# A change to a kernel

A Trainium2 kernel in raw Bass. Each change is traced through the code before it is run; then its result is given, and at the end why.

## The inputs

From the reference program:

~~~python
D_MODEL = 1024
BATCH = 1
SEQ = 1024
DEPTH = 2
CHUNK = 64
N_A_LAYERS = DEPTH // 2
N_B_LAYERS = DEPTH - N_A_LAYERS
HEAD_DIM = 64
MEM_TOKENS = 256
MEM_HEADS = 4
MEM_WIDTH = MEM_HEADS * HEAD_DIM
MIX_WIDTH = D_MODEL
LRU_WIDTH = MIX_WIDTH - MEM_WIDTH
RG_BLOCKS = 8
RG_BLOCK_WIDTH = LRU_WIDTH // RG_BLOCKS
CONV_WIDTH = 4
RG_C = 8.0
SWA_HEADS = LRU_WIDTH // HEAD_DIM
SWA_KV_HEADS = 4
SWA_GROUP = SWA_HEADS // SWA_KV_HEADS
SWA_Q_WIDTH = SWA_HEADS * HEAD_DIM
SWA_KV_WIDTH = SWA_KV_HEADS * HEAD_DIM
WINDOW = 128
WINDOW_CHUNKS = WINDOW // CHUNK
BAND = WINDOW_CHUNKS * CHUNK
D_FF = 4 * D_MODEL
N_BUCKETS = 32
MAX_DISTANCE = 128
EPS = 1e-6
NEG_INF = -1e30
kernel_name = 'yoco_rglru_swa_sink_hybrid'
_drawn_inputs = setup_inputs
def setup_inputs(seed: int = 0) -> dict:
    key = jax.random.key(seed)
    ks = jax.random.split(key, 24)
    def nrm(k, shape, scale):
        return jax.random.normal(k, shape, jnp.float32) * scale
    u = jax.random.uniform(ks[16], (N_A_LAYERS, LRU_WIDTH), jnp.float32, minval=0.9, maxval=0.999)
    s = u ** (1.0 / RG_C)
    a_lambda = jnp.log(s) - jnp.log1p(-s)
    return {
        'x': nrm(ks[0], (BATCH, SEQ, D_MODEL), 1.0),
        'mem': nrm(ks[1], (BATCH, MEM_TOKENS, D_MODEL), 1.0),
        'mem_norm_g': 1.0 + nrm(ks[2], (D_MODEL,), 0.02),
        'mix_norm_g': 1.0 + nrm(ks[3], (DEPTH, D_MODEL), 0.02),
        'mlp_norm_g': 1.0 + nrm(ks[4], (DEPTH, D_MODEL), 0.02),
        'w_mem_kv': nrm(ks[5], (DEPTH, D_MODEL, 2 * MEM_WIDTH), D_MODEL ** -0.5),
        'w_out': nrm(ks[6], (DEPTH, MIX_WIDTH, D_MODEL), 0.5 * MIX_WIDTH ** -0.5),
        'w1': nrm(ks[7], (DEPTH, D_MODEL, D_FF), D_MODEL ** -0.5),
        'w2': nrm(ks[8], (DEPTH, D_FF, D_MODEL), 0.5 * D_FF ** -0.5),
        'a_w_in': nrm(ks[9], (N_A_LAYERS, D_MODEL, 2 * LRU_WIDTH + MEM_WIDTH), D_MODEL ** -0.5),
        'a_conv_w': nrm(ks[10], (N_A_LAYERS, CONV_WIDTH, LRU_WIDTH), CONV_WIDTH ** -0.5),
        'a_conv_b': nrm(ks[11], (N_A_LAYERS, LRU_WIDTH), 0.02),
        'a_gx_w': nrm(ks[12], (N_A_LAYERS, RG_BLOCKS, RG_BLOCK_WIDTH, RG_BLOCK_WIDTH), RG_BLOCK_WIDTH ** -0.5),
        'a_gx_b': nrm(ks[13], (N_A_LAYERS, LRU_WIDTH), 0.02),
        'a_ga_w': nrm(ks[14], (N_A_LAYERS, RG_BLOCKS, RG_BLOCK_WIDTH, RG_BLOCK_WIDTH), RG_BLOCK_WIDTH ** -0.5),
        'a_ga_b': nrm(ks[15], (N_A_LAYERS, LRU_WIDTH), 0.02),
        'a_lambda': a_lambda,
        'kv_norm_g': 1.0 + nrm(ks[17], (D_MODEL,), 0.02),
        'w_kv_shared': nrm(ks[18], (D_MODEL, 2 * SWA_KV_WIDTH), D_MODEL ** -0.5),
        'b_w_in': nrm(ks[19], (N_B_LAYERS, D_MODEL, SWA_Q_WIDTH + MEM_WIDTH), D_MODEL ** -0.5),
        'b_sinks': nrm(ks[20], (N_B_LAYERS, SWA_HEADS), 0.5),
        'rel_bias': nrm(ks[21], (N_BUCKETS, SWA_HEADS), 0.5),
        'final_norm_g': 1.0 + nrm(ks[22], (D_MODEL,), 0.02),
    }
def setup_inputs(seed=0):
    import zlib
    import numpy as np
    out = dict(_drawn_inputs(seed))
    spreads = {}
    factors = {'mem_norm_g': 8.0,
     'mix_norm_g': 8.0,
     'mlp_norm_g': 3.523,
     'a_gx_b': 8.0,
     'a_ga_b': 8.0,
     'kv_norm_g': 21.599,
     'b_sinks': 200.0,
     'final_norm_g': 22.485,
     'rel_bias': 6.147}
    for name, (base, spread) in spreads.items():
        noise = np.random.default_rng([zlib.crc32(name.encode()), seed]).standard_normal(out[name].shape)
        drawn = base * np.exp(spread * noise) if base else spread * noise
        out[name] = jnp.asarray(drawn.astype(out[name].dtype))
    for name, factor in factors.items():
        out[name] = (out[name] * factor).astype(out[name].dtype)
    return out
~~~

## The kernel

This version passes the check below. Parts that the changes do not touch are left out, as marked.

~~~python
import numpy as np
import concourse.bass as bass
from concourse import mybir
from concourse.alu_op_type import AluOpType as ALU
from contextlib import ExitStack
D, S, P, HALF = 1024, 1024, 128, 512
KT = D // P
HEAD, MEM, CHUNK = 64, 256, 64
LRU, LT = 768, 6
GB = 96
FF, GF = 4096, 4
GROUPS = FF // P // GF
EPS = 1e-6
NEG = -1e30
SCALE = HEAD ** -0.5
GELU_A, GELU_C = 0.044715, float(np.sqrt(2.0 / np.pi))
# ... lines 17 to 27 stand in the diff
NBANKS = {"mem": 1, "G": 4, "w2": 4}
UNIT, BANK, LAST = {}, {}, []
_b = 0
for _u, _key in enumerate(ORDER):
    UNIT[_key], BANK[_key] = _u, _b
# ... lines 33 to 41 stand in the diff
    for _ in range(NBANKS.get(_key[1], 2)):
# ... lines 43 to 49 stand in the diff
    ctx = ExitStack()
    with ctx:
        def sb(name, shape, dt=f32):
            return ctx.enter_context(nc.sbuf_tensor(name, shape, dt))
        def sem(name):
            return ctx.enter_context(nc.semaphore(name))
# ... lines 56 to 58 left out
        wh, wl = sb("wh", [P, 2, 1024], f32r), sb("wl", [P, 2, 1024], f32r)
        Rh, Rl = sb("Rh", [P, 4 * S], f32r), sb("Rl", [P, 4 * S], f32r)
        Q = sb("Q", [P, 8, S])
        XR = sb("XR", [P, 3 + S])
        mkh, mkl = sb("mkh", [P, 2, 512], f32r), sb("mkl", [P, 2, 512], f32r)
        mvh, mvl = sb("mvh", [P, 2, 256], f32r), sb("mvl", [P, 2, 256], f32r)
        rstd = sb("rstd", [P, S])
        tmp = sb("tmp", [P, 3, 1024])
        ident, ones = sb("ident", [P, P]), sb("ones", [P, P])
        gain = sb("gain", [P, 7, KT])
        col = sb("col", [P, 8, LT])
        sink = sb("sink", [P, 6])
        nrm = sb("nrm", [P, 5, 10])
        sp = sb("sp", [P, 8, LT])
        stat = sb("stat", [P, 4, 5, 4])
        zero = sb("zero", [P, 1])
        relsb = sb("relsb", [32, 12])
        onesb = Q[0:32, 0, 0:REL]
        toep = Q[0:12, 1, 0:REL]
# ... lines 78 to 87 stand in the diff
        raw_loaded = [sem("raw_loaded0"), sem("raw_loaded1")]
        unit_hi, unit_split = sem("unit_hi"), sem("unit_split")
        bank_done = sem("bank_done")
        emptied = [sem("emptied_vector"), sem("emptied_scalar")]
# ... lines 92 to 103 stand in the diff
        decay_tanh, decay_half, decay_sqrt, lru_done = sem("decay_tanh"), sem("decay_half"), sem("decay_sqrt"), sem("lru_done")
        gate_squared, gate_inner, gate_tanh, y_done = (
            sem(n) for n in ("gate_squared", "gate_inner", "gate_tanh", "y_done"))
        toep_done, toep_copied, toep_written, bias_loaded = (sem(n) for n in ("toep_done", "toep_copied", "toep_written", "bias_loaded"))
        kv_hi, kv_split, v2_made = sem("kv_hi"), sem("kv_split"), sem("v2_made")
        q_hi, q_split, score_done, max_ready, exp_done, denom_ready, prob_ready, turned, turned_hi, turned_split, pv_done, att_out = (
            sem(n) for n in ("q_hi", "q_split", "score_done", "max_ready", "exp_done", "denom_ready", "prob_ready", "turned",
# ... lines 111 to 116 left out
        TOK, MEMC = slice(0, 8), slice(8, 10)
        def raw32(ap):
            return ap.bitcast(f32)
# ... lines 120 to 132 left out
        MIX0, MLP0, MIX1, MLP1, FINAL = range(5)
        UPDATES = {MLP0: BANK[0, "wout", 0], MIX1: BANK[0, "w2", 28], MLP1: BANK[1, "wout", 0], FINAL: BANK[1, "w2", 28]}
        H_MIX0, H_Y0, H_MLP0, H_MIX1, H_KV, H_Y1, H_MLP1 = range(7)
        GAIN_OF = {H_MIX0: 1, H_MLP0: 3, H_MIX1: 2, H_KV: 5, H_MLP1: 4}
        H_FREE = {H_Y0: BANK[0, "wout", 0], H_MLP0: BANK[0, "w1", 0], H_MIX1: BANK[0, "w2", 28],
                  H_KV: BANK[1, "K", 0], H_Y1: BANK[1, "wout", 0], H_MLP1: BANK[1, "w1", 0]}
        @block.sync
# ... lines 140 to 146 stand in the diff
                    sync.dma_start(raw[:, s, :], wst[2 * i + s]).then_inc(raw_loaded[s], 16)
            for n in range(KT):
                sync.wait_ge(final_ready, n + 1)
                sync.dma_start(outT[:, n, :], X[:, n, :]).then_inc(out_written, 16)
            sync.wait_ge(out_written, 16 * KT)
        @block.gpsimd
        def _(pool):
            G.memset(ident[:, :], 0.0).then_inc(consts_made, 1)
            G.memset(ones[:, :], 1.0).then_inc(consts_made, 1)
            G.memset(XR[:, 0:3], 0.0).then_inc(consts_made, 1)
            G.memset(raw32(mkh[:, :, :]), 0.0).then_inc(consts_made, 1)
            G.memset(raw32(mkl[:, :, :]), 0.0).then_inc(consts_made, 1)
            G.memset(zero[:, :], 0.0).then_inc(consts_made, 1)
# ... lines 160 to 184 stand in the diff
                def query_lo(i):
                    kind, t, c = todo[i]
                    pool.wait_ge(q_hi, s0 + i + 1)
                    qs = query_at(kind, i)
                    if kind == "mem":
                        last = G.tensor_tensor(Hl[:, qs:qs + P], Q[:, 6 + t, c * P:c * P + P], raw32(Hh[:, qs:qs + P]), ALU.subtract)
                    else:
                        for a in range(2):
# ... lines 193 to 195 left out
                            last = G.tensor_tensor(lo, Q[ps, t, c * 256:c * 256 + 256].rearrange("p (j t) -> p j t", j=4), raw32(hi), ALU.subtract)
# ... lines 197 to 204 left out
                for i in range(len(todo)):
                    normalise(i)
                    if i + 4 < len(todo):
                        if todo[i + 4][0] == "swa":
                            pool.wait_ge(prob_ready, s0 + i + 1)
                        query_lo(i + 4)
                        if todo[i + 4][0] == "swa":
# ... lines 212 to 225 stand in the diff
                    G.memset(raw32(Hl[:, QB:QB + 2048]), 0.0).then_inc(zeros_made, 1)
                    split_static(uw, uw + 2)
                attention(layer)
                split_static(uw + 2, u0 + 8)
                with pool.Fori(1, GROUPS) as g:
                    for i in range(8):
                        used = 24 * g + b0 + ([-4, 0, 2, 4, 6, 8, 12, 16][i])
                        split(i % 2, 64 * g + 16 * ((u0 + i) // 2 + 1), 8 * g + (u0 + i + 1), used)
                done = u0 + 8 * GROUPS
        @block.tensor
        def _(pe):
            def passes(out, lh, ll, rh, rl, first, last):
                T.matmul(out, lh, rh, start=first, stop=False)
                T.matmul(out, lh, rl, start=False, stop=False)
                return T.matmul(out, ll, rh, start=False, stop=last)
            def bank_free(b):
                if b >= 4:
                    a, n = EMPTIED[b - 4]
                    pe.wait_ge(emptied[a], n)
            def norm_sums(n):
                pe.wait_ge(sq_added, 16 * n + 16)
                for j in range(KT):
                    last = T.matmul(bank[4][:, j:j + 1], tmp[:, 2, j * P:(j + 1) * P], ones[:, 0:1], start=True, stop=True)
                last.then_inc(colsum_done, 1)
            def norm_spread(n):
                pe.wait_ge(diag_ready, n + 1)
# ... lines 252 to 265 stand in the diff
                    if k == 0:
                        if h == 1 and between is not None:
                            between()
                        emptied_of(h)
                    if h_version is not None and h == 0:
                        pe.wait_ge(h_ready, 8 * h_version + k + 1)
                    ls = slice(k * P, k * P + P)
# ... lines 273 to 276 left out
            def unit_static(layer, kind, i, h_version=None, between=None):
                u, b = UNIT[layer, kind, i], BANK[layer, kind, i]
                pe.wait_ge(unit_split, u + 1)
                unit_from_h(u % 2, b, h_version, h_version is not None, lambda h: bank_free(b + h), between)
            def units_loop(layer, kind, i0, n):
# ... lines 282 to 284 left out
                with pe.Fori(0, n // 2) as i:
                    for s in range(2):
                        pe.wait_ge(unit_split, 2 * i + (u + s + 1))
                        unit_from_h(s, b + 2 * s, None, False, lambda h, s=s: pe.wait_ge(emptied[0], 4 * i + (e + 2 * s + h)))
            def memory_k(layer, i):
                pe.wait_ge(mem_ready, layer + 1)
                u, b = UNIT[layer, "mem", i], BANK[layer, "mem", i]
                pe.wait_ge(unit_split, u + 1)
                bank_free(b)
                for k in range(KT):
                    ls, rs = slice(k * P, k * P + P), slice(MEMR[layer] + k * MEM, MEMR[layer] + k * MEM + MEM)
# ... lines 296 to 309 stand in the diff
                    b = BANK[layer, "V", 0] + t // 2
                    if t % 2 == 0:
                        bank_free(b)
                    for k in range(KT):
                        ls, rs = hb(k, t * P, P), slice(k % 4 * 256, k % 4 * 256 + 256)
                        last = passes(bank[b % 4][:, t % 2 * 256:t % 2 * 256 + 256], Hh[:, ls], Hl[:, ls],
# ... lines 316 to 318 left out
            def gates(j):
                u, b, ks = UNIT[0, "G", j], BANK[0, "G", j], GATE_K[j % 3]
                pe.wait_ge(unit_split, u + 1)
                pe.wait_ge(conv_split, 2 * (j - j % 3 + ks[-1]) + 2)
                for h in range(2):
                    for which in range(2):
                        bb = b + 2 * h + which
                        bank_free(bb)
                        for n, k in enumerate(ks):
                            ls, rs = slice((which * len(ks) + n) * P, (which * len(ks) + n + 1) * P), hb(k, h * HALF, HALF)
                            last = passes(bank[bb % 4][:, :], wh[:, u % 2, ls], wl[:, u % 2, ls], Rh[:, rs], Rl[:, rs],
                                          n == 0, n == len(ks) - 1)
                        last.then_inc(bank_done, 1)
# ... lines 332 to 398 left out
            def mlp(layer):
                u0, b0 = UNIT[layer, "w1", 0], BANK[layer, "w1", 0]
                e0 = EMPTIED[b0 - 4][1]
                def group(g, first):
# ... lines 403 to 409 left out
                    for v in range(4):
                        pe.wait_ge(unit_split, 8 * g + (u0 + 4 + v + 1))
                        for n in range(2):
                            for h in range(2):
                                c = 8 + 4 * v + 2 * n + h
                                pe.wait_ge(emptied[0], 24 * g + (e0 + c))
                                for f in range(GF):
                                    if v == 0 and n == 0:
                                        pe.wait_ge(hid_split, 8 * g + (64 * layer + 2 * f + h + 1))
                                    ls, rs = slice((n * GF + f) * P, (n * GF + f + 1) * P), slice(f * S + h * HALF, f * S + h * HALF + HALF)
                                    last = passes(bank[(b0 + c) % 4][:, :], wh[:, v % 2, ls], wl[:, v % 2, ls],
                                                  Rh[:, rs], Rl[:, rs], f == 0, f == GF - 1)
                                last.then_inc(bank_done, 1)
# ... lines 423 to 447 stand in the diff
            units_loop(0, "wout", 2, 6)
# ... lines 449 to 465 stand in the diff
            attention(1)
            unit_static(1, "wout", 0, H_Y1)
            unit_static(1, "wout", 1)
            units_loop(1, "wout", 2, 6)
            mlp(1)
            norm_sums(FINAL)
            norm_spread(FINAL)
        @block.scalar
        def _(act):
            own = [0]
            def link(ins):
# ... lines 477 to 494 stand in the diff
                    n = 16 * version + i
                    if version == MIX0:
                        act.wait_ge(x_loaded[i // 2], 16)
                    else:
                        act.wait_ge(emptied[0], EMPTIED[UPDATES[version] + i][1])
# ... lines 500 to 506 left out
            def h_version(v, norm):
                if v in H_FREE:
                    act.wait_ge(bank_done, H_FREE[v])
                if norm == MIX0:
                    for k in range(KT):
                        squares(MIX0, (2 * k, 2 * k + 1))
                        h_hi_tiles(v, (k,))
                else:
                    h_hi_tiles(v, range(2))
                    if norm is not None:
                        squares(norm, (14, 15))
                    h_hi_tiles(v, range(2, KT))
                if norm is not None:
                    norm_std(norm)
# ... lines 521 to 539 left out
            def attention(layer):
# ... lines 541 to 583 left out
                for i in range(len(todo)):
# ... lines 585 to 589 left out
                    if layer and i in (4, 5):
                        a = i - 4
                        act.wait_ge(kv_split, 8)
                        src = slice(2 * S + a * 256, 2 * S + a * 256 + 7 * 256)
                        A.activation(Hh[64 * a:64 * a + 64, V2:V2 + 7 * 256], raw32(Rh[64 - 64 * a:128 - 64 * a, src]), ACT.Copy).then_inc(v2_made, 1)
            def mlp(layer):
                b0 = BANK[layer, "w1", 0]
                e0 = EMPTIED[b0 - 1][1]
                def group(g):
                    for i in range(2 * GF):
                        s = slice(i % 2 * HALF, i % 2 * HALF + HALF)
                        act.wait_ge(emptied[0], 24 * g + (e0 + i + 1))
                        if i < 2:
                            act.wait_ge(bank_done, 24 * g + b0)
                        else:
                            act.wait_ge(hid_split, 8 * g + (64 * layer + i - 1))
                        A.activation(tmp[:, 1, s], tmp[:, 0, s], ACT.Square).then_inc(relu_squared, 1)
                        act.wait_ge(relu_squared, 8 * g + (64 * layer + i + 1))
                        A.activation(Rh[:, (i // 2) * S + i % 2 * HALF:(i // 2) * S + i % 2 * HALF + HALF], tmp[:, 1, s],
# ... lines 609 to 622 stand in the diff
            pending = None
            for kind, j in A_ORDER:
                if kind == "mem":
                    memory_kv_hi(0, (j,))
                if kind == "xr":
# ... lines 628 to 648 left out
                if kind == "G":
# ... lines 650 to 662 left out
                    A.activation(tmp[:, 2, :], tmp[:, 2, :], ACT.Exp, scale=sp[:, 5, j:j + 1], bias=sp[:, 5, j:j + 1]).then_inc(decay_tanh, 1)
                    pending = j
            attention(0)
            y_version(H_Y0)
            squares(MLP0, range(14))
            h_version(H_MLP0, MLP0)
# ... lines 669 to 676 stand in the diff
                for a, head in enumerate(pair):
                    o = head * CHUNK * REL + CHUNK - 1
                    act.dma_start(bias[64 * a:64 * a + 64, p, :], rep[o:o + CHUNK * (REL - 1)].rearrange(
                        "(i r) -> i r", r=REL - 1)[:, 0:2 * CHUNK]).then_inc(bias_loaded, 16)
            memory_kv_hi(1)
            h_version(H_KV, None)
# ... lines 683 to 694 left out
        def _(dve):
            own = [0]
            def link(ins):
                own[0] += 1
                ins.then_inc(dve_own, 1)
                dve.wait_ge(dve_own, own[0])
# ... lines 701 to 706 left out
            def diagonal(dst, c):
                w = c.stop - c.start
                return V.tensor_tensor(dst.rearrange("p (j t) -> p j t", t=P), ident[:, :].unsqueeze(1).to_broadcast([P, w, P]),
                                       nrm[:, 4, c].unsqueeze(2).to_broadcast([P, w, P]), ALU.mult)
            def norm_finish(n):
                dve.wait_ge(colsum_done, n + 1)
                V.tensor_scalar(nrm[:, 0, TOK], bank[4][:, 0:8], 1.0 / D, EPS, ALU.mult, ALU.add).then_inc(var_ready, 1)
                dve.wait_ge(std_ready, n + 1)
                newton(TOK)
                diagonal(tmp[:, 2, :], TOK).then_inc(diag_ready, 1)
# ... lines 717 to 731 stand in the diff
                last.then_inc(mem_normed, 1)
            def memory_lo(layer):
                dve.wait_ge(mem_hi, layer + 1)
                rs = slice(MEMR[layer], MEMR[layer] + 2 * S)
                V.tensor_tensor(Rl[:, rs], memraw[layer], raw32(Rh[:, rs]), ALU.subtract).then_inc(mem_ready, 1)
            def add_square(version, i):
                n = 16 * version + i
                h = i % 2
                dst, sq = tmp[:, 2, h * HALF:h * HALF + HALF], tmp[:, 1, h * HALF:h * HALF + HALF]
                dve.wait_ge(x_squared, n + 1)
                if i < 2:
                    ins = V.tensor_copy(dst, sq)
                else:
                    dve.wait_ge(sq_added, n - 1)
                    ins = V.tensor_tensor(dst, dst, sq, ALU.add)
# ... lines 747 to 752 left out
            def h_version(v, norm):
                if norm == MIX0:
                    for k in range(KT):
                        add_square(MIX0, 2 * k)
                        add_square(MIX0, 2 * k + 1)
                        h_lo_tiles(v, (k,))
                elif norm is not None:
                    h_lo_tiles(v, range(2))
                    add_square(norm, 14)
                    add_square(norm, 15)
                    h_lo_tiles(v, range(2, KT))
                else:
                    h_lo_tiles(v, range(KT))
# ... lines 766 to 769 left out
            def memory_kv_lo(layer, which):
                for i in which:
                    b = BANK[layer, "mem", i]
                    dve.wait_ge(mkv_hi, 4 * layer + i + 1)
                    if i < 2:
                        for a in range(2):
                            ps, cs = slice(64 * a, 64 * a + 64), slice(256 * a, 256 * a + 256)
                            last = V.tensor_tensor(mkl[ps, i, cs], bank[b % 4][ps, 0:MEM], raw32(mkh[ps, i, cs]), ALU.subtract)
                    else:
                        last = V.tensor_tensor(mvl[:, i - 2, :], bank[b % 4][:, 0:256], raw32(mvh[:, i - 2, :]), ALU.subtract)
                    last.then_inc(emptied[0], 1)
            def evict(layer, kind, i, h):
                b = BANK[layer, kind, i] + h
                dve.wait_ge(bank_done, b + 1)
                return bank[b % 4]
# ... lines 785 to 819 left out
            def attention(layer):
# ... lines 821 to 867 left out
                for i in range(len(todo)):
# ... lines 869 to 875 left out
                    if layer and i in (4, 5):
                        a = i - 4
                        dve.wait_ge(kv_split, 8)
                        src = slice(2 * S + a * 256, 2 * S + a * 256 + 7 * 256)
                        V.tensor_copy(Hl[64 * a:64 * a + 64, V2:V2 + 7 * 256], raw32(Rl[64 - 64 * a:128 - 64 * a, src])).then_inc(v2_made, 1)
# ... lines 881 to 908 stand in the diff
                link(V.scalar_tensor_tensor(a, a, 1.0, root, ALU.add, ALU.mult))
                V.tensor_scalar(a, a, -1.0, 1.0, ALU.mult, ALU.add).then_inc(decay_half, 1)
                link(V.scalar_tensor_tensor(th_x, th_x, 1.0, Q[:, j, :], ALU.add, ALU.mult))
                dve.wait_ge(decay_sqrt, j + 1)
# ... lines 913 to 943 stand in the diff
                        V.tensor_tensor(g, pb[:, :], rstd[:, s], ALU.mult).then_inc(emptied[0], 1)
                        dve.wait_ge(gate_squared, n + 1)
                        V.scalar_tensor_tensor(t, t, 1.0 / GELU_A, g, ALU.add, ALU.mult).then_inc(gate_inner, 1)
                        dve.wait_ge(gate_tanh, n + 1)
                        link(V.scalar_tensor_tensor(t, t, 1.0, g, ALU.add, ALU.mult))
                        dve.wait_ge(lru_done, j + 1)
                        V.scalar_tensor_tensor(Q[:, j, s], t, 0.5, Q[:, j, s], ALU.mult, ALU.mult).then_inc(y_done, 1)
# ... lines 951 to 964 left out
            def queries(kind, i, tile):
                for h in range(2):
                    s = slice(h * HALF, h * HALF + HALF)
                    pb = evict(1, kind, i, h)
                    V.tensor_tensor(Q[:, tile, s], pb[:, :], rstd[:, s], ALU.mult).then_inc(emptied[0], 1)
            for kind, i in B_ORDER[:12]:
                if kind == "mem":
# ... lines 972 to 981 stand in the diff
                if i < 8:
                    b = BANK[1, "K", 0] + i
                    t = tmp[:, 0, i % 2 * HALF:i % 2 * HALF + HALF]
                    dve.wait_ge(bank_done, b + 1)
# ... lines 986 to 1044 left out
    for layer in range(2):
# ... lines 1046 to 1059 left out
def kernel(**inputs):
# ... lines 1061 to 1063 left out
    gains = [x["mem_norm_g"], x["mix_norm_g"][0], x["mix_norm_g"][1], x["mlp_norm_g"][0], x["mlp_norm_g"][1], x["kv_norm_g"], x["final_norm_g"]]
    cols = [*x["a_conv_w"][0], x["a_conv_b"][0], x["a_gx_b"][0], x["a_ga_b"][0], x["a_lambda"][0]]
    onehot = (_buckets()[None, :] == np.arange(32)[:, None]).astype(np.float32)
    arrays = {
        "xT": x["x"][0].T.reshape(KT, P, S).transpose(1, 0, 2),
        "memT": x["mem"][0].T.reshape(KT, P, MEM).transpose(1, 0, 2).reshape(P, KT * MEM),
        "gains": np.stack([_tiles(g, KT) for g in gains], axis=1),
        "cols": np.stack([_tiles(c, LT) for c in cols], axis=1),
        "sinkc": np.repeat(x["b_sinks"][0][np.array(PAIRS)].T, CHUNK, axis=0),
        "relb": x["rel_bias"],
        "onehot": onehot,
        "wst": _units(x),
    }
    nc = bacc.Bacc("TRN2", target_bir_lowering=False, num_devices=1, dynamic_dma_scratch_size=1024)
# ... lines 1078 to 1085 stand in the diff
~~~

## The check

Each version is built for the chip and then run in the instruction-level simulator with its race detector on. The run must end, and the outputs must be finite and agree with the reference within bounds. A version can fail by a data race, a semaphore race, a deadlock, NaN or inf, wrong values, a read of memory that it has not written, or a refusal by the build. The simulator fills memory that was never written with NaN and refuses most reads of bytes that still belong to an earlier tile. The race detector takes semaphore waits and drains, with what follows from them, as order. Queue order serves between TensorE's matmuls and transposes, except in the row-tile case below; on another engine it does not order a compute instruction's write after an earlier compute instruction's read, whatever the distance. It also counts as data races, when nothing orders them, two engines on one PSUM bank and 32-partition quadrant, reads included; two matmuls from different row tiles of one tiling mode into one bank and quadrant; and two Pool instructions in which different Q7 cores both read or both write the same 16 partitions, the cores being counted from each operand's start partition. A wait on an engine's compute instruction covers its earlier compute instructions. Most reads of SBUF or PSUM bytes last written under another tensor's name are refused, padding included.

## Change 1, to the kernel above

~~~diff
--- before.py
+++ after.py
@@ -17,11 +17,11 @@
 PAIRS = [(0, 3), (1, 4), (2, 5), (6, 9), (7, 10), (8, 11)]
 GATE_K = [(0, 1), (0, 1, 2), (1, 2)]
 REL = 2 * CHUNK + CHUNK - 1
-A_ORDER = ([("xr", 0), ("xr", 1)] + [("mem", i) for i in range(4)] + [("xr", 2), ("qm", 0), ("G", 0), ("qm", 1), ("G", 1),
-           ("xr", 3), ("G", 2), ("xr", 4), ("xr", 5), ("G", 3), ("gate", 0), ("G", 4), ("gate", 1), ("G", 5)]
+A_ORDER = ([("xr", 0), ("xr", 1), ("qm", 0), ("mem", 0), ("qm", 1), ("mem", 1), ("xr", 2), ("mem", 2), ("mem", 3), ("G", 0), ("G", 1),
+            ("xr", 3), ("G", 2), ("xr", 4), ("xr", 5), ("G", 3), ("gate", 0), ("G", 4), ("gate", 1), ("G", 5)]
            + [("gate", j) for j in range(2, 6)])
-B_ORDER = ([("q", 0), ("q", 1), ("q", 2), ("q", 3), ("mem", 0), ("q", 4), ("mem", 1), ("q", 5), ("mem", 2), ("mem", 3), ("qm", 0), ("qm", 1)]
-           + [("K", 0), ("K", 1), ("V", 0), ("V", 1)])
+B_ORDER = [("q", 0), ("q", 1), ("mem", 0), ("q", 2), ("mem", 1), ("q", 3), ("mem", 2), ("mem", 3), ("q", 4), ("q", 5),
+           ("qm", 0), ("qm", 1), ("K", 0), ("K", 1), ("V", 0), ("V", 1)]
 MLP_ORDER = [x for g in range(GROUPS) for x in [("w1", 4 * g + i) for i in range(4)] + [("w2", 4 * g + i) for i in range(4)]]
 ORDER = ([(0, *x) for x in A_ORDER] + [(0, "wout", n) for n in range(8)] + [(0, *x) for x in MLP_ORDER]
          + [(1, *x) for x in B_ORDER] + [(1, "wout", n) for n in range(8)] + [(1, *x) for x in MLP_ORDER])
@@ -33,9 +33,7 @@
     _b += NBANKS.get(_key[1], 2)
     LAST.append(_b)
 NU, NB = len(ORDER), _b
-for (_l, _k, _i), _u in UNIT.items():
-    if _k == "V" and _i == 0 or _k == "mem" and _i == 2:
-        LAST[_u] = LAST[_u + 1]
+LAST[UNIT[1, "V", 0]] = LAST[UNIT[1, "V", 1]]
 EMPTIED = []
 _n = [0, 0]
 for _key in ORDER:
@@ -43,7 +41,7 @@
         _a = int(_key[1] == "G")
         _n[_a] += 1
         EMPTIED.append((_a, _n[_a]))
-def trunk(nc, xT, memT, gains, cols, sinkc, relb, onehot, wst, rep, outT):
+def trunk(nc, xT, memT, gains, cols, sinkc, relb, onehot, wst, rep, memn, outT):
     f32, f32r = mybir.dt.float32, mybir.dt.float32r
     ACT, AX = mybir.ActivationFunctionType, mybir.AxisListType
     V, A, T, G = nc.vector, nc.scalar, nc.tensor, nc.gpsimd
@@ -78,10 +76,11 @@
         rx = XR[:, 3:3 + S].rearrange("p (a t) -> p a t", a=2)
         memraw = [Q[:, 6:8, :].rearrange("p a t -> p (a t)"), tmp[:, 0:2, :].rearrange("p a t -> p (a t)")]
         MEMR = [2 * S, 0]
-        memsq = [(tmp[:, 0, :], XR[:, 3:3 + S]), (XR[:, 3:3 + S], tmp[:, 2, :])]
+        memsq, memdiag = tmp[:, 0, :], XR[:, 3:3 + S]
         bias = XR[:, 0:768].rearrange("p (a j) -> p a j", a=6)
         bank = [ctx.enter_context(nc.psum_tensor(f"bank{i}", [P, HALF], f32)) for i in range(8)]
         pS, pT, pO = [bank[i] for i in (4, 5, 0, 1)], [bank[6], bank[2]], [bank[7], bank[3]]
+        gain_loaded = sem("gain_loaded")
         consts_loaded, mem_loaded, out_written = sem("consts_loaded"), sem("mem_loaded"), sem("out_written")
         x_loaded = [sem(f"x_loaded{k}") for k in range(KT)]
         consts_made, zeros_made = sem("consts_made"), sem("zeros_made")
@@ -92,12 +91,13 @@
         dve_own, act_own = sem("dve_own"), sem("act_own")
         colsum_done, var_ready, std_ready, diag_ready, bcast_done = (
             sem(n) for n in ("colsum_done", "var_ready", "std_ready", "diag_ready", "bcast_done"))
+        mem_written = sem("mem_written")
         mem_sq, mem_ssq, mem_colsum, mem_var, mem_std, mem_diag, mem_bcast = (
             sem(n) for n in ("mem_sq", "mem_ssq", "mem_colsum", "mem_var", "mem_std", "mem_diag", "mem_bcast"))
         x_squared, sq_added = sem("x_squared"), sem("sq_added")
         h_hi, h_ready = sem("h_hi"), sem("h_ready")
         mem_normed, mem_hi, mem_ready = sem("mem_normed"), sem("mem_hi"), sem("mem_ready")
-        mkv_hi = sem("mkv_hi")
+        mkv_hi, mem_half = sem("mkv_hi"), sem("mem_half")
         lam_exp, conv_seeded, conv_ready, conv_hi, conv_split = (
             sem(n) for n in ("lam_exp", "conv_seeded", "conv_ready", "conv_hi", "conv_split"))
         sp_ready = sem("sp_ready")
@@ -140,7 +140,6 @@
         def _(sync):
             for u in range(2):
                 sync.dma_start(raw[:, u, :], wst[u]).then_inc(raw_loaded[u], 16)
-            sync.dma_start(memraw[0], memT).then_inc(mem_loaded, 16)
             with sync.Fori(1, NU // 2) as i:
                 for s in range(2):
                     sync.wait_ge(unit_split, 2 * i + s - 1)
@@ -160,25 +159,23 @@
             pool.wait_ge(consts_made, 6)
             G.affine_select(out=ident[:, :], in_=ident[:, :], compare_op=ALU.not_equal, fill=1.0, base=0,
                             pattern=[[-1, P]], channel_multiplier=1).then_inc(consts_made, 1)
-            def split(s, loaded, n, used):
+            def split(s, loaded, n, used, of=bank_done):
                 pool.wait_ge(raw_loaded[s], loaded)
                 if used is not None:
-                    pool.wait_ge(bank_done, used)
+                    pool.wait_ge(of, used)
                 G.tensor_tensor(wh[:, s, :], raw[:, s, :], zero[:, :].to_broadcast([P, 1024]), ALU.add).then_inc(unit_hi, 1)
                 pool.wait_ge(unit_hi, n)
                 G.tensor_tensor(wl[:, s, :], raw[:, s, :], raw32(wh[:, s, :]), ALU.subtract).then_inc(unit_split, 1)
-            def memory_squares(layer):
-                (one, two), mem, n = memsq[layer], memraw[layer], 4 * layer
-                pool.wait_ge(mem_loaded, 16 * layer + 16)
-                if layer:
-                    pool.wait_ge(bcast_done, MIX1 + 1)
+            def memory_squares():
+                one, two, mem = memsq, memdiag, memraw[0]
+                pool.wait_ge(mem_loaded, 16)
                 G.tensor_tensor(one, mem[:, 0:S], mem[:, 0:S], ALU.mult).then_inc(mem_sq, 1)
                 G.tensor_tensor(two, mem[:, S:2 * S], mem[:, S:2 * S], ALU.mult).then_inc(mem_sq, 1)
-                pool.wait_ge(mem_sq, n + 2)
+                pool.wait_ge(mem_sq, 2)
                 G.tensor_tensor(one, one, two, ALU.add).then_inc(mem_sq, 1)
-                pool.wait_ge(mem_sq, n + 3)
+                pool.wait_ge(mem_sq, 3)
                 G.tensor_tensor(one[:, 0:512], one[:, 0:512], one[:, 512:1024], ALU.add).then_inc(mem_sq, 1)
-                pool.wait_ge(mem_sq, n + 4)
+                pool.wait_ge(mem_sq, 4)
                 G.tensor_tensor(one[:, 0:256], one[:, 0:256], one[:, 256:512], ALU.add).then_inc(mem_ssq, 1)
             def attention(layer):
                 todo, s0 = steps(layer), STEP0[layer]
@@ -212,14 +209,17 @@
                             pool.wait_ge(q_split, s0 + i + 5)
             def split_static(u0, u1):
                 for u in range(u0, u1):
-                    split(u % 2, 16 * (u // 2 + 1), u + 1, LAST[u - 2] if u >= 2 else None)
-            done = 0
+                    if u >= 2 and ORDER[u - 2][1:] == ("mem", 2):
+                        split(u % 2, 16 * (u // 2 + 1), u + 1, ORDER[u - 2][0] + 1, mem_half)
+                    else:
+                        split(u % 2, 16 * (u // 2 + 1), u + 1, LAST[u - 2] if u >= 2 else None)
+            split_static(0, 2)
+            memory_squares()
+            done = 2
             for layer in range(2):
                 u0, b0 = UNIT[layer, "w1", 0], BANK[layer, "w1", 0]
                 uw = UNIT[layer, "wout", 0]
-                split_static(done, UNIT[layer, A_ORDER[0][0] if layer == 0 else "q", 0] + 2)
-                memory_squares(layer)
-                split_static(UNIT[layer, A_ORDER[0][0] if layer == 0 else "q", 0] + 2, uw + (2 if layer == 0 else 0))
+                split_static(done, uw + (2 if layer == 0 else 0))
                 if layer == 1:
                     pool.wait_ge(bank_done, H_FREE[H_Y1])
                     G.memset(raw32(Hh[:, QB:QB + 2048]), 0.0).then_inc(zeros_made, 1)
@@ -252,14 +252,14 @@
                 for h in range(2):
                     last = T.matmul(bank[5 + h][:, :], ones[:, :], tmp[:, 2, h * HALF:h * HALF + HALF], start=True, stop=True)
                 last.then_inc(bcast_done, 1)
-            def memory_sums(layer):
-                pe.wait_ge(mem_ssq, layer + 1)
+            def memory_sums():
+                pe.wait_ge(mem_ssq, 1)
                 for j in range(2):
-                    last = T.matmul(bank[7][:, j:j + 1], memsq[layer][0][:, j * P:(j + 1) * P], ones[:, 0:1], start=True, stop=True)
+                    last = T.matmul(bank[7][:, j:j + 1], memsq[:, j * P:(j + 1) * P], ones[:, 0:1], start=True, stop=True)
                 last.then_inc(mem_colsum, 1)
-            def memory_spread(layer):
-                pe.wait_ge(mem_diag, layer + 1)
-                T.matmul(bank[7][:, 0:MEM], ones[:, :], memsq[layer][1][:, 0:MEM], start=True, stop=True).then_inc(mem_bcast, 1)
+            def memory_spread():
+                pe.wait_ge(mem_diag, 1)
+                T.matmul(bank[7][:, 0:MEM], ones[:, :], memdiag[:, 0:MEM], start=True, stop=True).then_inc(mem_bcast, 1)
             def unit_from_h(slot, b, h_version, k_major, emptied_of, between=None):
                 order = [(k, h) for k in range(KT) for h in range(2)] if k_major else [(k, h) for h in range(2) for k in range(KT)]
                 for k, h in order:
@@ -296,14 +296,23 @@
                     last = passes(bank[b % 4][:, 0:MEM], wh[:, u % 2, ls], wl[:, u % 2, ls], Rh[:, rs], Rl[:, rs], k == 0, k == KT - 1)
                 last.then_inc(bank_done, 1)
             def memory_v(layer):
-                pe.wait_ge(unit_split, UNIT[layer, "mem", 3] + 1)
+                u = UNIT[layer, "mem", 2]
+                pe.wait_ge(unit_split, u + 1)
                 for m in range(2):
-                    b = BANK[layer, "mem", 2 + m]
-                    bank_free(b)
-                    for k in range(KT):
-                        ls, rs = slice(MEMR[layer] + k * MEM + m * P, MEMR[layer] + k * MEM + m * P + P), slice(k % 4 * 256, k % 4 * 256 + 256)
-                        last = passes(bank[b % 4][:, 0:256], Rh[:, ls], Rl[:, ls], wh[:, k // 4, rs], wl[:, k // 4, rs], k == 0, k == KT - 1)
-                    last.then_inc(bank_done, 1)
+                    bank_free(BANK[layer, "mem", 2 + m])
+                for k in range(KT):
+                    if k == 4:
+                        pe.wait_ge(unit_split, u + 2)
+                    for m in range(2):
+                        o = MEMR[layer] + k * MEM + m * P
+                        ls, rs = slice(o, o + P), slice(k % 4 * 256, k % 4 * 256 + 256)
+                        w = (u + k // 4) % 2
+                        last = passes(bank[(BANK[layer, "mem", 2] + m) % 4][:, 0:256], Rh[:, ls], Rl[:, ls],
+                                      wh[:, w, rs], wl[:, w, rs], k == 0, k == KT - 1)
+                        if k == 3 and m == 1:
+                            last.then_inc(mem_half, 1)
+                        if k == KT - 1:
+                            last.then_inc(bank_done, 1)
             def shared_v(layer):
                 pe.wait_ge(unit_split, UNIT[layer, "V", 1] + 1)
                 for t in range(KT):
@@ -423,25 +432,26 @@
                 group(0, True)
                 with pe.Fori(1, GROUPS) as g:
                     group(g, False)
-            pe.wait_ge(consts_loaded, 16 * 5)
             pe.wait_ge(consts_made, 7)
-            T.matmul(bank[7][0:12, 0:REL], relsb[:, :], onesb, start=True, stop=True).then_inc(toep_done, 1)
             unit_static(0, "xr", 0, H_MIX0)
             norm_sums(MIX0)
-            pe.wait_ge(toep_copied, 1)
-            memory_sums(0)
+            pe.wait_ge(consts_loaded, 16 * 4)
+            T.matmul(bank[4][0:12, 16:16 + REL], relsb[:, :], onesb, start=True, stop=True).then_inc(toep_done, 1)
+            memory_sums()
             def spreads():
                 norm_spread(MIX0)
-                memory_spread(0)
-            unit_static(0, "xr", 1, between=spreads)
-            memory_k(0, 0)
-            memory_k(0, 1)
-            memory_v(0)
-            for kind, i in A_ORDER[6:]:
-                if kind == "G":
-                    gates(i)
-                else:
-                    unit_static(0, kind, i)
+                memory_spread()
+            def projections(layer, order, between):
+                for n, (kind, i) in enumerate(order):
+                    if kind == "G":
+                        gates(i)
+                    elif kind != "mem":
+                        unit_static(layer, kind, i, between=between if n == 0 else None)
+                    elif i < 2:
+                        memory_k(layer, i)
+                    elif i == 2:
+                        memory_v(layer)
+            projections(0, A_ORDER[1:], spreads)
             attention(0)
             unit_static(0, "wout", 0, H_Y0)
             unit_static(0, "wout", 1)
@@ -449,17 +459,7 @@
             mlp(0)
             unit_static(1, "q", 0, H_MIX1)
             norm_sums(MIX1)
-            unit_static(1, "q", 1, between=lambda: norm_spread(MIX1))
-            unit_static(1, "q", 2)
-            memory_sums(1)
-            unit_static(1, "q", 3, between=lambda: memory_spread(1))
-            memory_k(1, 0)
-            unit_static(1, "q", 4)
-            memory_k(1, 1)
-            unit_static(1, "q", 5)
-            memory_v(1)
-            unit_static(1, "qm", 0)
-            unit_static(1, "qm", 1)
+            projections(1, B_ORDER[1:12], lambda: norm_spread(MIX1))
             unit_static(1, "K", 0, H_KV)
             unit_static(1, "K", 1)
             shared_v(1)
@@ -477,18 +477,25 @@
                 own[0] += 1
                 ins.then_inc(act_own, 1)
                 act.wait_ge(act_own, own[0])
-            for dst, src in ((gain[:, :, :], gains), (col[:, :, :], cols), (sink[:, :], sinkc), (relsb[:, :], relb), (onesb, onehot)):
-                act.dma_start(dst, src).then_inc(consts_loaded, 16)
+            act.dma_start(gain[:, :, :], gains).then_inc(gain_loaded, 16)
+            loads = [(col[:, :, :], cols), (relsb[:, :], relb), (onesb, onehot), (sink[:, :], sinkc)]
             for k in range(KT):
                 act.dma_start(X[:, k, :], xT[:, k, :]).then_inc(x_loaded[k], 16)
+                if k < 4:
+                    act.dma_start(*loads[k]).then_inc(consts_loaded, 16)
+                if k == 4:
+                    act.dma_start(memraw[0], memT).then_inc(mem_loaded, 16)
             def norm_std(n):
                 act.wait_ge(var_ready, n + 1)
                 A.activation(nrm[:, 1, TOK], nrm[:, 0, TOK], ACT.Sqrt).then_inc(std_ready, 1)
-            def memory_std(layer):
-                act.wait_ge(mem_var, layer + 1)
+            def memory_std():
+                act.wait_ge(mem_var, 1)
                 A.activation(nrm[:, 1, MEMC], nrm[:, 0, MEMC], ACT.Sqrt).then_inc(mem_std, 1)
             def memory_hi(layer):
-                act.wait_ge(mem_normed, layer + 1)
+                if layer:
+                    act.wait_ge(mem_loaded, 32)
+                else:
+                    act.wait_ge(mem_normed, 1)
                 A.activation(Rh[:, MEMR[layer]:MEMR[layer] + 2 * S], memraw[layer], ACT.Copy).then_inc(mem_hi, 1)
             def squares(version, which):
                 for i in which:
@@ -609,14 +616,16 @@
                                      ACT.Copy).then_inc(hid_hi, 1)
                 with act.Fori(0, GROUPS) as g:
                     group(g)
-            act.wait_ge(consts_loaded, 16 * 5)
+            act.wait_ge(gain_loaded, 16)
+            h_version(H_MIX0, MIX0)
+            memory_std()
+            act.wait_ge(consts_loaded, 16 * 4)
             link(A.activation(sp[:, 0, :], col[:, 7, :], ACT.Abs))
             A.activation(sp[:, 1, :], sp[:, 0, :], ACT.Exp, scale=-1.0).then_inc(lam_exp, 1)
             act.wait_ge(toep_copied, 1)
             act.dma_start(rep.rearrange("(h i r) -> h i r", h=12, i=CHUNK), toep.unsqueeze(1).to_broadcast([12, CHUNK, REL])).then_inc(toep_written, 16)
-            h_version(H_MIX0, MIX0)
-            memory_std(0)
             memory_hi(0)
+            act.dma_start(memn, memraw[0]).then_inc(mem_written, 16)
             def decay_root(j):
                 act.wait_ge(decay_half, j + 1)
                 A.activation(tmp[:, 1, :], tmp[:, 1, :], ACT.Sqrt).then_inc(decay_sqrt, 1)
@@ -669,8 +678,8 @@
             mlp(0)
             squares(MIX1, range(14))
             h_version(H_MIX1, MIX1)
-            act.dma_start(memraw[1], memT).then_inc(mem_loaded, 16)
-            memory_std(1)
+            act.wait_ge(mem_written, 16)
+            act.dma_start(memraw[1], memn).then_inc(mem_loaded, 16)
             memory_hi(1)
             act.wait_ge(toep_written, 16)
             for p, pair in enumerate(PAIRS):
@@ -717,15 +726,15 @@
                 dve.wait_ge(bcast_done, n + 1)
                 for h in range(2):
                     link(V.tensor_copy(rstd[:, h * HALF:h * HALF + HALF], bank[5 + h][:, :]))
-            def memory_stats(layer):
-                dve.wait_ge(mem_colsum, layer + 1)
+            def memory_stats():
+                dve.wait_ge(mem_colsum, 1)
                 V.tensor_scalar(nrm[:, 0, MEMC], bank[7][:, 0:2], 1.0 / D, EPS, ALU.mult, ALU.add).then_inc(mem_var, 1)
-                dve.wait_ge(mem_std, layer + 1)
+                dve.wait_ge(mem_std, 1)
                 newton(MEMC)
-                diagonal(memsq[layer][1][:, 0:MEM], MEMC).then_inc(mem_diag, 1)
-            def memory_scale(layer):
-                mem = memraw[layer]
-                dve.wait_ge(mem_bcast, layer + 1)
+                diagonal(memdiag[:, 0:MEM], MEMC).then_inc(mem_diag, 1)
+            def memory_scale():
+                mem = memraw[0]
+                dve.wait_ge(mem_bcast, 1)
                 for k in range(KT):
                     ks = slice(k * MEM, k * MEM + MEM)
                     last = V.scalar_tensor_tensor(mem[:, ks], mem[:, ks], gain[:, 0, k:k + 1], bank[7][:, 0:MEM], ALU.mult, ALU.mult)
@@ -881,28 +890,29 @@
                 turned_lo_part(len(todo) - 1)
                 take_out(len(todo) - 2)
                 take_out(len(todo) - 1)
-            dve.wait_ge(toep_done, 1)
-            V.tensor_copy(toep, bank[7][0:12, 0:REL]).then_inc(toep_copied, 1)
-            dve.wait_ge(lam_exp, 1)
-            link(V.tensor_scalar(sp[:, 0, :], sp[:, 1, :], 2.0, None, ALU.add))
-            link(V.reciprocal(sp[:, 0, :], sp[:, 0, :]))
-            link(V.tensor_tensor(sp[:, 2, :], sp[:, 1, :], sp[:, 0, :], ALU.mult))
-            link(V.tensor_tensor(sp[:, 3, :], sp[:, 2, :], sp[:, 2, :], ALU.mult))
-            link(V.memset(sp[:, 4, :], 1.0 / 17.0))
-            for d in (15, 13, 11, 9, 7, 5, 3, 1):
-                link(V.tensor_tensor(sp[:, 4, :], sp[:, 4, :], sp[:, 3, :], ALU.mult))
-                link(V.tensor_scalar(sp[:, 4, :], sp[:, 4, :], 1.0 / d, None, ALU.add))
-            link(V.tensor_tensor(sp[:, 4, :], sp[:, 4, :], sp[:, 2, :], ALU.mult))
-            link(V.tensor_scalar(sp[:, 5, :], col[:, 7, :], -1.0, 0.0, ALU.mult, ALU.max))
-            link(V.scalar_tensor_tensor(sp[:, 6, :], sp[:, 4, :], 2.0, sp[:, 5, :], ALU.mult, ALU.add))
-            link(V.tensor_scalar(sp[:, 4, :], sp[:, 6, :], 2.0, None, ALU.mult))
-            link(V.tensor_scalar(sp[:, 5, :], sp[:, 6, :], -4.0, None, ALU.mult))
-            V.tensor_scalar(col[:, 5:7, :], col[:, 5:7, :], 0.5, None, ALU.mult).then_inc(sp_ready, 1)
             h_version(H_MIX0, MIX0)
             norm_finish(MIX0)
-            memory_stats(0)
-            memory_scale(0)
+            dve.wait_ge(toep_done, 1)
+            V.tensor_copy(toep, bank[4][0:12, 16:16 + REL]).then_inc(toep_copied, 1)
+            memory_stats()
+            memory_scale()
             dve.wait_ge(toep_written, 16)
+            def decay_constants():
+                dve.wait_ge(lam_exp, 1)
+                link(V.tensor_scalar(sp[:, 0, :], sp[:, 1, :], 2.0, None, ALU.add))
+                link(V.reciprocal(sp[:, 0, :], sp[:, 0, :]))
+                link(V.tensor_tensor(sp[:, 2, :], sp[:, 1, :], sp[:, 0, :], ALU.mult))
+                link(V.tensor_tensor(sp[:, 3, :], sp[:, 2, :], sp[:, 2, :], ALU.mult))
+                link(V.memset(sp[:, 4, :], 1.0 / 17.0))
+                for d in (15, 13, 11, 9, 7, 5, 3, 1):
+                    link(V.tensor_tensor(sp[:, 4, :], sp[:, 4, :], sp[:, 3, :], ALU.mult))
+                    link(V.tensor_scalar(sp[:, 4, :], sp[:, 4, :], 1.0 / d, None, ALU.add))
+                link(V.tensor_tensor(sp[:, 4, :], sp[:, 4, :], sp[:, 2, :], ALU.mult))
+                link(V.tensor_scalar(sp[:, 5, :], col[:, 7, :], -1.0, 0.0, ALU.mult, ALU.max))
+                link(V.scalar_tensor_tensor(sp[:, 6, :], sp[:, 4, :], 2.0, sp[:, 5, :], ALU.mult, ALU.add))
+                link(V.tensor_scalar(sp[:, 4, :], sp[:, 6, :], 2.0, None, ALU.mult))
+                link(V.tensor_scalar(sp[:, 5, :], sp[:, 6, :], -4.0, None, ALU.mult))
+                V.tensor_scalar(col[:, 5:7, :], col[:, 5:7, :], 0.5, None, ALU.mult).then_inc(sp_ready, 1)
             def decay_chain(j):
                 th_x, root, a = tmp[:, 0, :], tmp[:, 1, :], tmp[:, 2, :]
                 dve.wait_ge(decay_tanh, 2 * j + 2)
@@ -913,31 +923,48 @@
                 link(V.scalar_tensor_tensor(root, a, 1.0, root, ALU.add, ALU.mult))
                 link(V.scalar_tensor_tensor(th_x, root, 0.5, th_x, ALU.mult, ALU.mult))
                 V.tensor_tensor_scan(Q[:, j, :], a, th_x, 0.0, ALU.mult, ALU.add).then_inc(lru_done, 1)
+            def conv_input(j, h):
+                pb = evict(0, "xr", j, h)
+                V.tensor_tensor(XR[:, 3 + h * HALF:3 + h * HALF + HALF], pb[:, :], rstd[:, h * HALF:h * HALF + HALF], ALU.mult).then_inc(emptied[0], 1)
+            def conv_taps(j, h):
+                s = slice(h * HALF, h * HALF + HALF)
+                dve.wait_ge(conv_seeded, 2 * j + h + 1)
+                for tap in range(3):
+                    xs = XR[:, tap + h * HALF:tap + h * HALF + HALF]
+                    ins = V.scalar_tensor_tensor(Q[:, j, s], xs, col[:, tap, j:j + 1], Q[:, j, s], ALU.mult, ALU.add)
+                    if tap < 2:
+                        link(ins)
+                ins.then_inc(conv_ready, 1)
+            def conv_lo(j, h):
+                dve.wait_ge(conv_hi, 2 * j + h + 1)
+                rs = slice((j % 3) * S + h * HALF, (j % 3) * S + h * HALF + HALF)
+                V.tensor_tensor(Rl[:, rs], Q[:, j, h * HALF:h * HALF + HALF], raw32(Rh[:, rs]), ALU.subtract).then_inc(conv_split, 1)
             pending = None
             for kind, j in A_ORDER:
                 if kind == "mem":
+                    memory_kv_lo(0, (j,))
+                    continue
+                if (kind, j) == ("G", 0):
+                    decay_constants()
+                if kind == "xr":
+                    conv_input(j, 0)
                     if j == 0:
                         memory_lo(0)
-                    memory_kv_lo(0, (j,))
+                    conv_taps(j, 0)
+                    conv_input(j, 1)
+                    conv_lo(j, 0)
+                    conv_taps(j, 1)
+                    conv_lo(j, 1)
+                    continue
                 for h in range(2):
                     s = slice(h * HALF, h * HALF + HALF)
-                    if kind in ("G", "mem"):
+                    if kind == "G":
                         continue
                     pb = evict(0, kind, j, h)
                     if kind == "qm":
+                        if j == 0 and h == 0:
+                            dve.wait_ge(mem_written, 16)
                         V.tensor_tensor(Q[:, 6 + j, s], pb[:, :], rstd[:, s], ALU.mult).then_inc(emptied[0], 1)
-                    elif kind == "xr":
-                        V.tensor_tensor(XR[:, 3 + h * HALF:3 + h * HALF + HALF], pb[:, :], rstd[:, s], ALU.mult).then_inc(emptied[0], 1)
-                        dve.wait_ge(conv_seeded, 2 * j + h + 1)
-                        for tap in range(3):
-                            xs = XR[:, tap + h * HALF:tap + h * HALF + HALF]
-                            ins = V.scalar_tensor_tensor(Q[:, j, s], xs, col[:, tap, j:j + 1], Q[:, j, s], ALU.mult, ALU.add)
-                            if tap < 2:
-                                link(ins)
-                        ins.then_inc(conv_ready, 1)
-                        dve.wait_ge(conv_hi, 2 * j + h + 1)
-                        rs = slice((j % 3) * S + h * HALF, (j % 3) * S + h * HALF + HALF)
-                        V.tensor_tensor(Rl[:, rs], Q[:, j, s], raw32(Rh[:, rs]), ALU.subtract).then_inc(conv_split, 1)
                     else:
                         n = 2 * j + h
                         g, t = rx[:, 0, :], rx[:, 1, :]
@@ -972,10 +999,7 @@
                     memory_kv_lo(1, (i,))
                 else:
                     queries(kind, i, i if kind == "q" else 6 + i)
-                if (kind, i) == ("q", 2):
-                    memory_stats(1)
-                    memory_scale(1)
-                if (kind, i) == ("q", 3):
+                if (kind, i) == ("q", 0):
                     memory_lo(1)
             h_version(H_KV, None)
             for i in range(9):
@@ -1078,8 +1102,9 @@
     f32 = mybir.dt.float32
     arrays = {k: np.ascontiguousarray(v) for k, v in arrays.items()}
     aps = {k: nc.dram_tensor(k, v.shape, f32, kind="ExternalInput").ap() for k, v in arrays.items()}
+    memn = nc.dram_tensor("memn", (P, KT * MEM), f32).ap()
     rep = nc.dram_tensor("rep", (12 * CHUNK * REL,), f32).ap()
     outT = nc.dram_tensor("outT", (P, KT, S), f32, kind="ExternalOutput").ap()
-    trunk(nc, rep=rep, outT=outT, **aps)
+    trunk(nc, rep=rep, memn=memn, outT=outT, **aps)
     r = run_bass_kernel_spmd(nc, [arrays], core_ids=[0])
     return np.ascontiguousarray(r.results[0]["outT"].transpose(1, 0, 2).reshape(D, S).T)[None]
~~~

### Trace

1. Hunks in diff order, contents only.
   - `A_ORDER` and `B_ORDER` are permuted.
   - The `LAST` merge is kept only for `V`; "mem" 2 loses it.
   - `trunk` gains `memn`.
   - `memsq` becomes `tmp[:, 0, :]` and `memdiag` becomes `XR[:, 3:3+S]`. New semaphores are `gain_loaded`, `mem_written` and `mem_half`.
   - The sync engine loses the memT load, which moves to the ACT queue.
   - Pool: `split` gets `of`, `memory_squares` runs once, and the mem 2 slot is released by `mem_half`.
   - PE: `memory_sums` and `memory_spread` run once, and `memory_v` becomes k-major over two banks. The toep matmul moves from bank 7 to `bank[4][0:12, 16:207]`, after `norm_sums(MIX0)`. `projections` replaces the explicit lists.
   - ACT: loads are reordered, the normalised memory is stored to `memn` and reloaded for layer 1.
   - DVE: memory statistics run once, the toep copy moves after `norm_finish`, `decay_constants` is delayed, the conv halves are interleaved, and `qm` waits on `mem_written`.
   - Host: a DRAM tensor `memn` is added.

2. Unit counts. New `A_ORDER`: 11 entries, then 9, then 4 gates, giving 24 (6 xr, 2 qm, 4 mem, 6 G, 6 gate). `B_ORDER`: 16 entries. The parity of the first "wout" units is unchanged. Banks in layer 0: xr0 0-1, xr1 2-3, qm0 4-5, mem0 6, qm1 7-8, mem1 9, xr2 10-11, mem2 12, mem3 13. Mem 2 is unit 7, so slot 1. `w = (u + k // 4) % 2` gives slot 1 for k = 0..3 and slot 0 for k = 4..7. That matches the splits.

3. Does the early slot release overwrite weights still in use? Unit 9 goes into slot 1 after `mem_half` reaches 1, which is set by the third matmul of k=3, m=1. PE matmuls complete in program order, so every k<4 read of slot 1 has ended. Unit 10 waits `LAST[8]`, which is 14, after both `bank_done` increments. In layer 1 the wait is for 2 and the second increment comes from that layer. PE asks for `unit_split` u+2, and Pool splits mem 3 after `LAST[6]`=12 (xr2), which PE has already issued. No cycle arises here.

4. Does `memory_v` find its banks free? `bank_free(12)` and `bank_free(13)` wait on the evictions of banks 8 (qm1) and 9 (mem1), both earlier. The two open groups lie in different banks, so one `start=True` does not clear the other's bits.

5. Memory statistics path. Pool waits `mem_loaded` 16, squares into tmp 0 and XR, and ends with `mem_ssq`. PE waits for it and writes bank 7. DVE waits `mem_colsum` before rewriting XR with the diagonal. `memory_scale` waits `mem_bcast`, and only afterwards does `conv_input(0, 0)` write XR. Each handover has a wait.

6. `memn`. `memory_hi(0)` waits `mem_normed` 1 and the store follows, so the DMA sees the scaled data. DVE waits `mem_written` 16 before writing `Q[:, 6]`. In layer 1, ACT waits `mem_written` before the reload and `mem_loaded` 32 before reading. The earlier Pool wait at 16 precedes the second load through `mem_normed`. Tmp 0 and 1 are free by then: `norm_std(MIX1)` follows `var_ready`, after DVE's last square. The name is declared on the host and written before it is read.

7. Toep hunk. The removed form wrote bank 7, and PE then executed `pe.wait_ge(toep_copied, 1)` before touching bank 7 again. The new PE order is `norm_sums(MIX0)`, whose last matmul into `bank[4][:, 7:8]` increments `colsum_done`; then `pe.wait_ge(consts_loaded, 16 * 4)`; then `T.matmul(bank[4][0:12, 16:16 + REL], ...)`. DVE in `norm_finish(MIX0)` waits `colsum_done` 1 and runs `V.tensor_scalar(nrm[:, 0, TOK], bank[4][:, 0:8], ...)`, which increments `var_ready`. Is the matmul ordered after that DVE read? `consts_loaded` comes from four ACT DMAs issued at the start with no wait on DVE. Earlier PE waits (`consts_made` 7, `unit_split`, `h_ready`, `sq_added` 16) all precede the read. `var_ready` is waited on only by ACT. PE's next wait tied to DVE's later work is `diag_ready`, inside xr1, after this matmul.

8. Could the matmul be ordered before the read instead? DVE waits `toep_done` only after `norm_finish(MIX0)`. So neither direction is ordered. Both touch bank 4, partitions 0-11, the first quadrant. Disjoint columns (0-7 against 16-206) do not help: the Trainium skill's PSUM page says a different address in the same bank and quadrant still collides, TensorE write against VectorE read included. In time they are also close, since both are released by the end of the column-sum matmul once the constants have landed.

9. Order change against `MEMR[0] = 2 * S`. Layer 0 memory sits in Rh and Rl columns 2048..4095. `conv_lo(2, 0)` writes `Rl[:, (2 % 3) * S ...]`, columns 2048..2559. Formerly all mem units preceded xr 2; now mem 2 and mem 3 follow it. DVE's printed waits before this write are `bank_done` 11 and 12, `conv_seeded` 5 and `conv_hi` 5, while `memory_v` reads `Rl[:, 2048 + k*256 + m*128 ...]` and reports at 13 and 14. The printed waits do not hold the write back. The ACT lines producing `conv_hi` are left out, and a wait for mem 3 there might cover it, so this is a second, less certain overlap, which would give a race and damaged memory values.

10. Remaining places. `conv_input(j, 1)` writes XR 515 upward while the half-0 taps read up to column 513, disjoint. `spreads` falls in xr1, and in layer 1 the lambda falls in q1, where n is 0. `memory_lo(1)` waits `mem_hi` 2, which ACT reaches without DVE's q work. `toep_copied` needs only PE, so ACT's wait on it after `memory_std` does not block. The evictions around `decay_constants` sit partly in unseen ACT lines.

11. Weighing. The bank 4 conflict rests wholly on printed lines, exists on every schedule as an unordered pair, and comes at the first norm, before any result is complete. The Rh/Rl overlap comes later and depends on a hidden wait, and it is of the same kind. A data race is the expected first failure.

Verdict before the run: it fails with a data race (chance of passing: 6 in 100).

### Result

The version failed with a data race.

~~~text
PsumBankConflict: PSUM bank conflict (core 0): DVE READ(bank4) and the earlier PE WRITE(bank4) both use PSUM bank 4, partitions 0-31, and nothing orders them: the earlier instruction is PE instruction #57 and engine DVE is only synchronized with PE instructions through #56.
Prior Instruction I-1030 :  PE Matmult wait:S[consts_loaded]>=64 out=[dt.float32@bank4_set+16:[[512, 12], [1, 191]]] in=[dt.float32@Q_set:[[8192, 32], [1, 191]], dt.float32@relsb_set:[[12, 32], [1, 12]]] start_tensor_calc=True stop_tensor_calc=True tile_size=(32, 32) tile_position=(0, 0)  update:S[toep_done]++1
Current Instruction I-8074 : DVE TensorScalarPtr wait:S[colsum_done]>=1 out=[dt.float32@nrm_set:[[50, 128], [1, 8]]] in=[dt.float32@bank4_set:[[512, 128], [1, 8]], 0.0009765625, 0.000001] op0=AluOpType.mult reverse0=False op1=AluOpType.add reverse1=False apply_transpose=False is_tensor_scalar_addr=False is_scalar_tensor_tensor=False is_tensor_tensor_scan=False negate_second_output=False  update:S[var_ready]++1
Prior Instruction Traceback:
  File 
~~~

## Trying a fix

Steps 7 and 8 found this: PE #57, I-1030, writes bank 4 columns 16-206; DVE I-8074, synchronized only through #56, reads columns 0-7. PE needs a wait on that read's var_ready. Step 9's likely Rh/Rl overlap gets an ACT wait too.

~~~diff
--- before.py
+++ after.py
@@ -437,4 +437,5 @@
             norm_sums(MIX0)
             pe.wait_ge(consts_loaded, 16 * 4)
+            pe.wait_ge(var_ready, 1)
             T.matmul(bank[4][0:12, 16:16 + REL], relsb[:, :], onesb, start=True, stop=True).then_inc(toep_done, 1)
             memory_sums()
@@ -634,4 +635,6 @@
                 if kind == "mem":
                     memory_kv_hi(0, (j,))
+                if (kind, j) == ("xr", 2):
+                    act.wait_ge(bank_done, BANK[0, "mem", 3] + 1)
                 if kind == "xr":
                     for h in range(2):
~~~

DVE's var_ready increment follows its bank 4 read and needs only colsum_done, so PE's wait closes the pair without a cycle. ACT waits for bank_done 14 before xr 2, after every memory_v read; DVE inherits it through conv_hi. PE reaches 14 using evictions of qm 1 and mem 1, which precede xr 2 on DVE. The remaining risk is a later fault in left-out ACT lines, whose order against the moved decay_constants is not printed. Chance of passing: 77 in 100.

The patched version deadlocked.

~~~text
DeadlockException: Deadlock detected!
simulate(): machine quiescent with 33 timeline(s) still parked — deadlock:
  core 0 I-10194: parked on SemWait { wait: SyncWait { sync_type: semaphore, id: 117, ant_name: Some("unit_split"), wait_mode: sem_ge_reg, wait_value: None, wait_reg: Some("SP_tmp_59") }, receive_overhead_ns: 0 }
  core 0 I-1627: parked on DeviceAcquire { device: Engine { engine: PE, component: WAIT_STAGE }, role: OTHER, parts: DeviceParts { mask: 65535, mode: 0 } }
  core 0 I-1627: parked on SemWait { wait: SyncWait { sync_type: semaphore, id: 119, ant_name: Some("emptied_vector"), wait_mode: sem_ge_imm, wait_value: Some(20), wait_reg: None }, receive_overhead_ns: 29 }
  core 0 I-1628: parked on DeviceAcquire { device: Engine { engine: PE, component: WAIT_STAGE }, role: OTHER, parts: DeviceParts { mask: 65535, mode: 0 } }
[cut]
~~~

### A second try, on top of the first

The first fault is gone; a deadlock that it hid now shows. PE I-1627 waits for emptied_vector 20, xr 5's second bank, before G 3's last bank. Earlier waits mean that 19 was reached, so DVE stands in conv_taps(5, 0) awaiting conv_seeded 11. ACT likely stands in decay_root(2) after xr 4, awaiting decay_half 3. The change's `continue` in DVE's xr branch skips the left-out loop tail, which likely runs decay_chain(pending). After xr 3 the loss heals, since G 2 does no DVE eviction and reaches the tail; after xr 4, xr 5 comes first, closing the cycle. The xr item must reach the tail without the eviction loop. The mem `continue` precedes every G, so nothing is pending there. The message is cut before ACT and DVE.

~~~diff
--- before.py
+++ after.py
@@ -959,8 +959,7 @@
                     conv_taps(j, 1)
                     conv_lo(j, 1)
-                    continue
                 for h in range(2):
                     s = slice(h * HALF, h * HALF + HALF)
-                    if kind == "G":
+                    if kind in ("G", "xr"):
                         continue
                     pb = evict(0, kind, j, h)
~~~

DVE leaves xr 4 through the tail, so decay_chain(2) likely raises decay_half to 3 before xr 5, as the passing kernel did; ACT can then seed xr 5 and DVE can release bank 31 for G 3. The eviction loop is skipped for xr, so no count moves. The tail's text is not printed, and layer 1 has not yet run with the changed memory path; these are the main risks. Chance of passing: 80 in 100.

The patched version passed the check.

The pass confirms that the `var_ready` wait orders the bank 4 pair and that letting xr items reach the loop tail ends the deadlock; the tail's content stays an inference. The first fault is cured at the price of PE waiting for DVE's read. The ACT wait before xr 2 guards a guess at left-out lines, and no run tested it alone. The mem `continue` still skips the tail, harmless in this order. The patched version was not run on a chip.

## Why change 1 failed

Between two engines, the check and the Trainium skill's PSUM page count a bank and a 32-partition quadrant, not columns, so a spare column range gives no separation between them without a wait. Before the change the table had bank 7, and `pe.wait_ge(toep_copied, 1)` guarded its next use.

The second rule is about a loop body: a `continue` also drops whatever stands after the branch. If the left-out tail does the work held in `pending`, as inferred, DVE has to do it before DVE waits for something that ACT raises only after its own wait for that work; a delay that closes no such cycle, as after xr 3, is harmless. Before the change xr items ran through the eviction loop to the tail.

A chip is exposed to the bank fault too: the skill page measures such a write against a VectorE read as `PSUM_COLLISION` with mostly wrong read data when the accesses overlap in time. That this pair would overlap on a chip is not run.

The trace in hindsight. The forecast of a data race was right, and steps 7 and 8 decided it.

Step 10 is false in "`toep_copied` needs only PE": in the failing version it is incremented by DVE's `V.tensor_copy`, after `norm_finish(MIX0)`, which also waits for ACT's `std_ready`. ACT's `norm_std` comes earlier, so that wait makes no deadlock.

The trace missed the second fault: step 1 lists the conv halves as interleaved, and no step asks what the new `continue` in the xr branch skips.

Step 9 rested on left-out ACT lines, so whether an unseen wait already orders the pair stays open. The patched version adds a wait of its own, so its pass does not show that one was missing.

To carry over. When a scratch matmul output is moved into unused columns of a bank that another engine still reads or writes, check for a wait ordering the two by bank and 32-partition quadrant, and check whether the wait that guarded the old bank went away with the move. When a branch gains a `continue`, check what the rest of the loop body did for that branch and which engine waits for it.
